# A change to a kernel

A Trainium2 kernel in raw Bass. Each change is traced through the code before it is run; then its result is given, and at the end why.

## The inputs

From the reference program:

~~~python
D_MODEL = 2048
BATCH = 1
SEQ = 256
DEPTH = 2
CHUNK = 64
EPS = 1e-6
D_POOL = D_MODEL // 2
POOL_WINDOWS = (2, 4, 8, 16)
N_POOL_GROUPS = len(POOL_WINDOWS)
POOL_GROUP = D_POOL // N_POOL_GROUPS
D_CONV = D_MODEL // 2
CONV_K = 31
D_AB_IN = D_POOL + 2 * D_CONV
D_SHORT = D_MODEL
SHORT_K = 3
D_FF = 4 * D_MODEL
N_EVEN = (DEPTH + 1) // 2
N_ODD = DEPTH // 2
DEPTH_2 = 1
N_ATT_HEADS = 8
HEAD_DIM = 128
ATT_WIDTH = N_ATT_HEADS * HEAD_DIM
MOBA_BLOCK = 256
MOBA_TOPK = 3
Q_CHUNK = 128
N_SGU_GROUPS = 8
SGU_GROUP_DIM = 128
SGU_WIDTH = N_SGU_GROUPS * SGU_GROUP_DIM
SGU_CHUNK = 128
IN_SPLITS = (ATT_WIDTH, ATT_WIDTH, ATT_WIDTH, ATT_WIDTH,
             SGU_WIDTH, SGU_WIDTH, SGU_WIDTH,
             D_MODEL, D_MODEL)
IN_WIDTH = 4 * ATT_WIDTH + 3 * SGU_WIDTH + 2 * D_MODEL
NEG_INF = -1e30
_drawn_inputs = setup_inputs
def setup_inputs(seed=0):
    out = dict(first_inputs(seed))
    for name, value in second_inputs(seed + 1).items():
        if name != "x":
            out[name + "_2"] = value
    return out
def setup_inputs(seed=0):
    import zlib
    import numpy as np
    out = dict(_drawn_inputs(seed))
    spreads = {}
    factors = {'ffn_pre_g': 2.84,
     'ffn_post_g': 3.299,
     'conv_ln_g': 4.443,
     'conv_ln_b': 5.141,
     'norm_g_2': 8.0,
     'q_norm_g_2': 30.011,
     'k_norm_g_2': 30.722,
     'sgu_norm_g_2': 27.69,
     'b_spatial_2': 5.959}
    for name, (base, spread) in spreads.items():
        noise = np.random.default_rng([zlib.crc32(name.encode()), seed]).standard_normal(out[name].shape)
        drawn = base * np.exp(spread * noise) if base else spread * noise
        out[name] = __import__('jax').numpy.asarray(drawn.astype(out[name].dtype))
    for name, factor in factors.items():
        out[name] = (out[name] * factor).astype(out[name].dtype)
    return out
~~~

## The kernel

This version passes the check below. Parts that the changes do not touch are left out, as marked.

~~~python
import numpy as np
import concourse.bass as bass
from concourse import mybir
from concourse.alu_op_type import AluOpType as ALU
from collections import namedtuple
from contextlib import ExitStack
F32 = mybir.dt.float32
F32R = mybir.dt.float32r
ACT = mybir.ActivationFunctionType
AXIS = mybir.AxisListType
P = 128
TOK = 256
NT = TOK // P
D = 2048
CH = 512
GK = CH // P
NG = D // CH
# ... lines 18 to 26 left out
HD = 128
HPC = CH // HD
SCALE = float(HD) ** -0.5
GELU_A = 0.044715
GELU_B = 2.0 * (2.0 / np.pi) ** 0.5
W_ATT = HEADS * HD
RAW_SLOTS = 3
SPLIT_SLOTS = 6
HELD = 4
AUX_BANKS = 4
# ... lines 37 to 43 stand in the diff
_at = 0
for _name, _n in (("mix_pre0", 16), ("mix_pre1", 16), ("ffn_pre0", 16), ("ffn_pre1", 16), ("pre2", 16),
                  ("pool_scale", 8), ("conv_b", 8), ("ln_g", 8), ("ln_b", 8), ("b_spatial", 8),
                  ("q_g", 1), ("k_g", 1)):
    ROWS[_name] = _at
    _at += _n
# ... lines 50 to 54 left out
FIRST_COL = COL_SHORT + SHORT_ROWS
N_PAR = FIRST_COL + 16
ROW_BLOCKS = (N_ROWS, CONV_ROWS, CONV_ROWS, SHORT_ROWS)
PRE_COL = (FIRST_COL, ROWS["ffn_pre0"], ROWS["mix_pre1"], ROWS["ffn_pre1"], ROWS["pre2"])
Chunk = namedtuple("Chunk", "w row0 nk col0 buf group0 halves by_token")
C_L0, C_M0, C_L1, C_M1, C_L2 = 0, 14, 62, 78, 126
N_CHUNKS = 160
# ... lines 62 to 65 left out
def chunk_table(t):
    table = [None] * N_CHUNKS
    def put(c, w, row0, nk, col0, buf, group0, halves, by_token=False):
        table[c] = Chunk(w, row0, nk, col0, buf, group0, halves, by_token)
    def pre(p):
# ... lines 71 to 95 left out
    for r, (part, j) in enumerate(((0, 0), (0, 1), (1, 0), (1, 1), (2, 0), (2, 1), (3, 0), (3, 1), (5, 0), (5, 1),
                                   (4, 0), (6, 0), (4, 1), (6, 1))):
        put(C_L2 + r, w, 0, 16, part * W_ATT + j * CH, "A", 0, pre(4))
    for n in range(NG):
        r = C_L2 + 14 + 4 * n
        put(r, w, 0, 16, 7 * W_ATT + n * CH, "A", 0, pre(4))
        put(r + 1, w, 0, 16, 7 * W_ATT + D + n * CH, "A", 0, pre(4))
        put(r + 2, t["w_proj_a_2"][0], 0, 8, n * CH, "B", 0, lambda g: ("ao", g))
        put(r + 3, t["w_proj_b_2"][0], 0, 8, n * CH, "B", 2, lambda g: ("zb", g - 2))
        put(C_L2 + 30 + n, t["w_out_2"][0], 0, 16, n * CH, "A", 0, lambda g: ("merged", g), n == NG - 1)
# ... lines 106 to 111 left out
ATT_RATE = 0.76
def att_tasks(r, i):
    step = 8 * (r - 8) + i
    return ATT_TASKS[int(ATT_RATE * step):int(ATT_RATE * (step + 1))] if 8 <= r < 14 else []
TAPS = [(j, k, b) for j in range(2) for k in range(CONV_K) for b in range(4)]
def taps_at(c, i):
    step = {2: 0, 3: 8, 4: 16, 5: 24, 6: 32, 7: 36, 8: 40}.get(c, -1) + i - 1
    return TAPS[TAPS_PER_STEP * step:TAPS_PER_STEP * (step + 1)] if 2 <= c <= 8 and step >= 0 else []
def pre_fills(p):
    return [("pre", p, g, tt) for tt in range(NT) for g in range(2)] + \
           [("pre", p, g, h) for g in range(2, NG) for h in range(2)]
def aux_order():
    two = range(2)
    yield from [("first",)]
    yield from [("pre", 0, g, h) for g in range(NG) for h in two]
    yield from [("rows",)]
    yield from [("vg", 0, h) for h in two]
    yield from [("vg", 1, h) for h in two]
    for j in two:
        yield from [("win", j, h) for h in two] + [("mix", j, h) for h in two]
    yield from [("ln", tt, h) for tt in two for h in two]
    yield from [("silu", j, h) for j in two for h in two]
    for layer in two:
        yield from pre_fills(1 + 2 * layer)
        yield from [("h", layer, b, j, h) for b in range(NB) for j in two for h in two]
        if layer == 0:
            yield from pre_fills(2)
            for j in range(NG):
                yield from [("cu", j, h) for h in two] + [("bg", j, h) for h in two]
# ... lines 141 to 162 left out
        self.sem, self.at, self.said = sem, {k: n + 1 for n, k in enumerate(keys)}, 0
    def of(self, *key):
        return self.at[key]
# ... lines 166 to 169 left out
def build(nc, t):
    ctx = ExitStack()
    with ctx:
        def sbuf(name, cols, dt=F32):
            return ctx.enter_context(nc.sbuf_tensor(name, [P, cols], dt))[:, :]
        def semaphore(name):
# ... lines 176 to 178 left out
        chunks = chunk_table(t)
        n_steps = [c.nk // STEP_K for c in chunks]
        STAGE = (0, C_M0, C_L1, C_M1, C_L2, N_CHUNKS)
        SEQ = []
        for first, end in zip(STAGE[:-1], STAGE[1:]):
# ... lines 184 to 189 left out
        STEPS = len(SEQ)
        POS = {step: s for s, step in enumerate(SEQ)}
        S0 = [POS[c, 0] for c in range(N_CHUNKS)] + [STEPS]
        S_END = [POS[c, n_steps[c] - 1] + 1 for c in range(N_CHUNKS)]
# ... lines 194 to 202 left out
        ident = sbuf("ident", P)
# ... lines 204 to 211 left out
        halves = {}
# ... lines 213 to 218 left out
        bank = [ctx.enter_context(nc.psum_tensor(f"bank{i}", [P, CH], F32))[:, :] for i in range(8)]
# ... lines 220 to 241 left out
        merged = acc
# ... lines 243 to 250 left out
        def par_col(name, k):
            at = (ROWS[name] if name in ROWS else name) + k
            return par[:, at:at + 1]
        raw_loaded = [semaphore(f"raw_loaded{i}") for i in range(RAW_SLOTS)]
        hi_made, lo_made, step_done = semaphore("hi_made"), semaphore("lo_made"), semaphore("step_done")
        x_loaded = [semaphore(f"x_loaded{i}") for i in range(NG)]
        par_loaded, first_loaded, pool_w_loaded = (semaphore(n) for n in ("par_loaded", "first_loaded", "pool_w_loaded"))
        gain_loaded, ws_loaded, sgu_loaded, out_written = (
            semaphore(n) for n in ("gain_loaded", "ws_loaded", "sgu_loaded", "out_written"))
        tiles = range(NT)
        two = range(2)
        by_token = [c for c in range(N_CHUNKS) if chunks[c].by_token]
        FINISH = [[10, 11, 12, 13], [down_chunk(0, NB - 1, n) for n in range(NG)],
                  [C_L1 + 12 + n for n in range(NG)], [down_chunk(1, NB - 1, n) for n in range(NG)]]
        def evicted_by(c):
# ... lines 266 to 273 left out
                    return "DVE"
            if c < C_M1:
                return "DVE" if (c - C_L1) % 3 == 1 else "ACT"
            r = c - C_L2
            if r < 14:
                return "DVE" if r in (6, 7, 11, 13) else "ACT"
# ... lines 280 to 286 stand in the diff
        sum_made = signal("sum_made", [(p, n, tt) for p in range(4) for n in range(NG) for tt in tiles])
        par_made = signal("par_made", [("first",)] + [("rows", b) for b in range(4)])
        hi_cast = signal("hi_cast", CAST)
        stat_made = signal("stat_made", [(p, tt) for p in range(5) for tt in tiles])
        conv_fed = signal("conv_fed", [("vg", j, h) for j in two for h in two] + [("cu", j, h) for j in range(NG) for h in two])
        tap_made = signal("tap_made", [tap for tap in TAPS if tap[2] >= 2])
# ... lines 293 to 303 left out
        lo_cast = signal("lo_cast", CAST)
        ROOTS = [("pre", 0), ("ln", 0), ("ln", 1)]
        for p in range(4):
            ROOTS += [("post", p, 0), ("post", p, 1), ("pre", p + 1)]
        ROOTS += [("qk", r) for r in range(4)] + [("vb", j) for j in two]
        total_made = signal("total_made", [k for k in ROOTS if k[0] in ("post", "qk", "vb", "ln")])
        mean_made = signal("mean_made", ROOTS)
        acc_made = signal("acc_made", [(p, n, tt) for p in range(4) for n in range(NG) for tt in tiles])
        x_made = signal("x_made", [(p, g, tt) for p in range(4) for gs in ((0, 1), (2, 3)) for g, tt in
# ... lines 313 to 330 left out
        set_up = signal("set_up", [("ident0",), ("ident",), ("half",), ("mask0",), ("mask1",), ("mask2",), ("pad",), ("spad",)])
# ... lines 332 to 345 left out
                    return sum_made.sem, sum_made.of(p, n, tt)
            took = act_took if evicted_by(c) == "ACT" else dve_took
            return took.sem, took.of(c, tt)
        def aux_done(key):
            kind = key[0]
            if kind == "first":
# ... lines 352 to 357 stand in the diff
                return conv_fed.sem, conv_fed.of(*key)
            said = {"win": pooled_made, "ln": ln_made, "silu": sig_made, "bg": y_made, "qk": qk_made, "ws": ws_made,
                    "sgu": sgu_made, "sc": masked, "pt": probs_made}
            if kind in said:
                return said[kind].sem, said[kind].of(*key[1:])
            return o_made.sem, o_made.of(key[1], 1)
# ... lines 364 to 375 left out
        def z_done(key):
            kind, rest = key[0], key[1:]
            if kind == "rows":
                return aux_filled.sem, aux_filled.of("rows")
            by_pe = {"v": "vg", "u": "win", "p": "mix", "c": "cu", "b": "bg", "qk": "qk", "ub": "zb", "h": "h", "ws": "ws"}
            if kind in by_pe:
                return aux_filled.sem, aux_filled.of(by_pe[kind], *rest, 1)
            if kind == "n":
                return aux_filled.sem, aux_filled.of("silu", 1, 1)
# ... lines 385 to 401 left out
        def aux_bank(*key):
            return bank[4 + AUX_N[key] % AUX_BANKS]
        def main_bank(c, tt):
            return bank[2 * (c % 2) + tt]
        def wait_chunk(e, c, tt):
            if chunks[c].by_token and tt == 0:
                e.wait_ge(tile0_done.sem, tile0_done.of(c))
            else:
                e.wait_ge(step_done, S_END[c])
# ... lines 411 to 420 left out
        def sync_program(e):
            def load_x(g):
                e.dma_start(x[:, :, g * CH:(g + 1) * CH], x_dram[:, :, g * CH:(g + 1) * CH]).then_inc(x_loaded[g], 16)
            def load_weights(n):
# ... lines 425 to 428 left out
                if n >= RAW_SLOTS:
                    e.wait_ge(lo_made, STEPS_PER_LOAD * (n - RAW_SLOTS + 1))
                e.dma_start(w_raw[:, slot, :].rearrange("p (k c) -> p k c", k=GK), src).then_inc(raw_loaded[slot], 16)
            def load_gain(p):
                src = (t["mix_post_g"][0], t["ffn_post_g"][0], t["mix_post_g"][1], t["ffn_post_g"][1])[p]
                if p == 0:
                    e.wait_ge(aux_filled.sem, aux_filled.of("win", 1, 1))
# ... lines 436 to 477 left out
            e.wait_ge(out_written, 16 * NG * NT)
# ... lines 479 to 481 left out
        def since(c, i, before):
            return POS[c, i] - S_END[before]
        def split_to(e, one, at, s):
            while at[0] <= min(s, STEPS - 1):
                one(e, at[0])
                at[0] += 1
        def split_steps(e, stage, one, at):
            first, end = S0[STAGE[stage]], S_END[STAGE[stage + 1] - 1]
# ... lines 490 to 496 stand in the diff
        def split_hi(e, s):
            n, part = divmod(s, STEPS_PER_LOAD)
            raw = w_raw[:, n % RAW_SLOTS, part * STEP_K * CH:(part + 1) * STEP_K * CH]
            if part == 0:
                e.wait_ge(raw_loaded[n % RAW_SLOTS], 16 * (n // RAW_SLOTS + 1))
            if s >= SPLIT_SLOTS:
                e.wait_ge(step_done, s - SPLIT_SLOTS + 1)
            e.activation(w_hi[:, s % SPLIT_SLOTS, :], raw, ACT.Copy).then_inc(hi_made, 1)
        def split_lo(e, s):
            n, part = divmod(s, STEPS_PER_LOAD)
            raw = w_raw[:, n % RAW_SLOTS, part * STEP_K * CH:(part + 1) * STEP_K * CH]
            slot = s % SPLIT_SLOTS
            e.wait_ge(hi_made, s + 1)
            e.tensor_tensor(w_lo[:, slot, :], raw, w_hi[:, slot, :].bitcast(F32), ALU.subtract).then_inc(lo_made, 1)
        def step_matmuls(e, c, i, which, done):
            ch, s = chunks[c], POS[c, i]
            hi, lo = halves[ch.buf]
            slot, n = s % SPLIT_SLOTS, n_steps[c]
            for k in range(STEP_K):
                kt = GK * ch.group0 + i * STEP_K + k
                wh, wl = (v[:, slot, k * CH:(k + 1) * CH] for v in (w_hi, w_lo))
                for tt in which:
                    tok = slice(tt * P, (tt + 1) * P)
                    ps = main_bank(c, tt)
                    first, last = i == 0 and k == 0, i == n - 1 and k == STEP_K - 1
                    e.matmul(ps, lo[:, kt, tok], wh, start=first, stop=False)
                    e.matmul(ps, hi[:, kt, tok], wl, start=False, stop=False)
# ... lines 524 to 538 stand in the diff
                    e.wait_ge(sem, value)
        def matmul_steps(e, stage):
            first, end = S0[STAGE[stage]], S_END[STAGE[stage + 1] - 1]
            for s in range(first + (HELD if stage > 0 else 0), end - HELD):
                c, i = SEQ[s]
                wait_step(e, c, i, tiles)
                step_matmuls(e, c, i, tiles, step_done)
                yield c, i
        def pe_program(e):
            def aux_begin(*key):
                n = AUX_N[key]
                if n >= AUX_BANKS:
                    sem, value = aux_done(aux[n - AUX_BANKS])
                    e.wait_ge(sem, value)
                return aux_bank(*key)
            def turn(src, *key):
                for h in two:
                    view = aux_begin(*key, h).rearrange("p (k t) -> p k t", k=2)
                    for k in two:
                        for tt in tiles:
                            f = (2 * h + k) * P
                            ins = e.transpose(view[:, k, tt * P:(tt + 1) * P], src(tt, slice(f, f + P)), ident)
                    ins.then_inc(aux_filled(*key, h), 1)
            def turn_x(p, g):
                if p == 0:
                    e.wait_ge(x_loaded[g], 16)
                else:
                    e.wait_ge(x_made.sem, x_made.of(p - 1, g, 1))
                turn(lambda tt, f: x[:, tt, g * CH + f.start:g * CH + f.stop], "pre", p, g)
            def turn_tile(p, g, tt):
                e.wait_ge(x_made.sem, x_made.of(p - 1, g, tt))
                b4 = aux_begin("pre", p, g, tt)
                for k in range(GK):
                    f = g * CH + k * P
                    ins = e.transpose(b4[:, k * P:(k + 1) * P], x[:, tt, f:f + P], ident)
                ins.then_inc(aux_filled("pre", p, g, tt), 1)
            def held_steps(c, which, done=None):
                for i in range(n_steps[c] - HELD, n_steps[c]):
                    wait_step(e, c, i, which)
                    step_matmuls(e, c, i, which, done if done is not None else tile0_done(c) if i == n_steps[c] - 1 else None)
            def boundary(p):
                c, f = STAGE[p] - 1, STAGE[p]
                held_steps(c, (0,))
# ... lines 582 to 596 stand in the diff
            e.wait_ge(first_loaded, 16)
            e.transpose(aux_begin("first")[:, 0:16], first_rows, ident[0:16, 0:16]).then_inc(aux_filled("first"), 1)
            turn_x(0, 0)
            for c, i in matmul_steps(e, 0):
                if c == 0 and i in (0, 2, 4):
                    turn_x(0, 1 + i // 2)
                if (c, i) == (0, 5):
                    e.wait_ge(par_loaded, 16 * 13)
                    b4 = aux_begin("rows")
                    for b, n in enumerate(ROW_BLOCKS):
                        ins = e.transpose(b4[:, b * P:b * P + n], rows[0:n, b * P:(b + 1) * P], ident[0:n, 0:n])
                    ins.then_inc(aux_filled("rows"), 1)
# ... lines 609 to 612 left out
                if (c, i) in ((5, 1), (6, 0)):
                    windows(e, aux_begin, c - 5)
                if (c, i) in ((5, 2), (6, 1)):
                    mix_pooled(e, aux_begin, c - 5)
                if (c, i) in ((8, 3), (9, 0)):
# ... lines 618 to 621 left out
                    for h in two:
                        b4 = aux_begin("ln", tt, h)
                        for b in range(4):
                            ins = e.transpose(b4[:, b * P:(b + 1) * P], conv_out[:, 4 * h + b, tt * P:(tt + 1) * P], ident)
                        ins.then_inc(aux_filled("ln", tt, h), 1)
# ... lines 627 to 646 left out
            for c, i in matmul_steps(e, 4):
# ... lines 648 to 654 left out
                if (r, i) == (5, 3):
                    e.wait_ge(ws_kept.sem, ws_kept.of())
                    raw = z_flat[z_slot("ws")].rearrange("p (g c) -> p g c", g=HEADS)
                    for h in two:
                        b4 = aux_begin("ws", h)
                        for g in range(4):
                            ins = e.transpose(b4[:, g * P:(g + 1) * P], raw[:, 4 * h + g, :], ident)
                        ins.then_inc(aux_filled("ws", h), 1)
                if (r, i) in ((11, 1), (13, 1)):
# ... lines 664 to 666 left out
                    for tt in tiles:
                        b4 = aux_begin("sgu", j, tt)
                        for k in range(HPC):
                            g = HPC * j + k
                            ins = e.matmul(b4[:, k * HD:(k + 1) * HD], ws_T[:, g, :], vg[:, tt, g * HD:(g + 1) * HD],
                                           start=True, stop=True)
                        ins.then_inc(aux_filled("sgu", j, tt), 1)
# ... lines 674 to 685 left out
        def windows(e, aux_begin, j):
# ... lines 687 to 689 left out
            for h in two:
                g = 2 * j + h
                view = aux_begin("win", j, h).rearrange("p (k t) -> p k t", k=2)
                for k in two:
                    f = slice((2 * h + k) * P, (2 * h + k + 1) * P)
                    e.matmul(view[:, k, :], z[:, u, 0, f], band0[:, g, :], start=True, stop=False)
                    ins = e.matmul(view[:, k, P:], z[:, u, 1, f], band1[:, g, :], start=False, stop=True)
                ins.then_inc(aux_filled("win", j, h), 1)
        def mix_pooled(e, aux_begin, j):
            e.wait_ge(pool_w_loaded, 16)
            pooled = z_flat[z_slot("p", j)].rearrange("p (c t) -> p c t", c=GK)
            for h in two:
# ... lines 702 to 704 left out
                for e_ in two:
                    for k in two:
                        ins = e.matmul(view[:, e_, :], pool_w[:, g, k, e_ * P:(e_ + 1) * P], pooled[:, 2 * h + k, :],
                                       start=k == 0, stop=k == 1)
                ins.then_inc(aux_filled("mix", j, h), 1)
# ... lines 710 to 719 left out
        def pe_attention(e, aux_begin, turn, task, h):
            if task == "scores":
# ... lines 722 to 724 left out
                e.matmul(ps[:, TOK:3 * P], q_T[:, h, 0:P], k_T[:, h, 0:P], start=True,
                         stop=True).then_inc(aux_filled("sc", h), 1)
            elif task == "turn":
                b4 = aux_begin("pt", h)
                e.wait_ge(exp_made.sem, exp_made.of(h))
                for b in range(3):
                    ins = e.transpose(b4[:, b * P:(b + 1) * P], scores[:, h % 2, b * P:(b + 1) * P], ident)
                ins.then_inc(aux_filled("pt", h), 1)
            elif task == "values":
                b4 = aux_begin("av", h)
# ... lines 735 to 739 left out
                e.matmul(b4[:, HD:2 * HD], probs_T[:, P:2 * P], v_tok[:, 1, c], start=False,
                         stop=True).then_inc(aux_filled("av", h), 1)
            elif task == "out":
                e.wait_ge(o_made.sem, o_made.of(HPC * h + HPC - 1, 1))
                turn(lambda tt, f: att[:, tt, h * CH + f.start:h * CH + f.stop], "ao", h)
        def act_program(e):
            at = [0]
            def scaled(c, out, func=ACT.Copy, free=None):
                e.wait_ge(root_made.sem, root_made.of("pre", layer_of(c)))
# ... lines 749 to 751 left out
                for tt in tiles:
                    wait_chunk(e, c, tt)
                    e.activation(out(tt), main_bank(c, tt), func,
                                 scale=rs(layer_of(c))[:, tt:tt + 1]).then_inc(act_took(c, tt), 1)
# ... lines 756 to 758 left out
            def hi_scaled(buf, kt, gains, *key):
                view = aux_bank(*key).rearrange("p (k t) -> p k t", k=2)
                e.wait_ge(aux_filled.sem, aux_filled.of(*key))
                e.activation(halves[buf][0][:, kt, :], view[:, 0, :], ACT.Copy, scale=gains[0])
                e.activation(halves[buf][0][:, kt + 1, :], view[:, 1, :], ACT.Copy, scale=gains[1]).then_inc(hi_cast(*key), 1)
            def hi_x(p, g):
                for h in two:
                    kt = GK * g + 2 * h
                    hi_scaled("A", kt, [par_col(PRE_COL[p], kt + k) for k in two], "pre", p, g, h)
            def hi_tile(p, g, tt):
                e.wait_ge(aux_filled.sem, aux_filled.of("pre", p, g, tt))
                for k in range(GK):
# ... lines 771 to 777 stand in the diff
                    kt = GK * group + 2 * h
                    e.wait_ge(aux_filled.sem, aux_filled.of(*key, h))
                    e.activation(halves[buf][0][:, kt:kt + 2, :], view, ACT.Copy).then_inc(hi_cast(*key, h), 1)
            def statistics(p):
                for tt in tiles:
                    if p == 0:
                        for g in range(NG):
                            e.wait_ge(x_loaded[g], 16)
                    else:
                        e.wait_ge(x_made.sem, x_made.of(p - 1, NG - 1, tt))
                    e.activation(acc[:, tt, :], x[:, tt, :], ACT.Square,
                                 accum_out=cols(NT, "ss", p)[:, tt:tt + 1]).then_inc(stat_made(p, tt), 1)
            def squares(p, n, tt):
                e.wait_ge(acc_made.sem, acc_made.of(p, n, tt))
                e.activation(main_bank(FINISH[p][n], tt), acc[:, tt, n * CH:(n + 1) * CH], ACT.Square,
                             accum_out=cols(NT * NG, "post", p)[:, tt * NG + n:tt * NG + n + 1]).then_inc(sum_made(p, n, tt), 1)
            def copy_acc(c, n):
                for tt in tiles:
                    wait_chunk(e, c, tt)
                    e.activation(acc[:, tt, n * CH:(n + 1) * CH], main_bank(c, tt), ACT.Copy).then_inc(act_took(c, tt), 1)
# ... lines 798 to 811 stand in the diff
                    hi_x(p, 2)
                if (c, i) == (STAGE[p] + 1, 2):
                    hi_x(p, 3)
                if (c, i) == (STAGE[p], 4):
                    statistics(p)
            e.wait_ge(aux_filled.sem, aux_filled.of("first"))
            e.activation(par[:, FIRST_COL:FIRST_COL + 16], aux_bank("first")[:, 0:16], ACT.Copy).then_inc(par_made("first"), 1)
            e.wait_ge(par_made.sem, par_made.of("first"))
            hi_x(0, 0)
            for s in range(STEPS_PER_LOAD):
                split_hi(e, s)
                at[0] += 1
            for c, i in split_steps(e, 0, split_hi, at):
                last = i == n_steps[c] - 1
                if c < 4 and last:
                    to_z(c, ACT.Sigmoid if c % 2 else ACT.Copy, "g" if c % 2 else "v", c // 2)
                if c in (4, 5) and last:
                    to_z(c, ACT.Copy, "u", c - 4)
# ... lines 830 to 836 left out
                if (c, i) == (0, 5):
                    e.wait_ge(aux_filled.sem, aux_filled.of("rows"))
                    col = 0
                    for b, n in enumerate(ROW_BLOCKS):
                        e.activation(par[:, col:col + n], aux_bank("rows")[:, b * P:b * P + n],
                                     ACT.Copy).then_inc(par_made("rows", b), 1)
# ... lines 843 to 845 left out
                if (c, i) in ((2, 1), (4, 1)):
                    j = (c - 2) // 2
                    e.wait_ge(set_up.sem, set_up.of("pad"))
                    for h in two:
                        b = GK * j + 2 * h
                        e.wait_ge(aux_filled.sem, aux_filled.of("vg", j, h))
                        e.activation(conv_in[:, b:b + 2, PAD:], aux_bank("vg", j, h).rearrange("p (k t) -> p k t", k=2),
                                     ACT.Copy).then_inc(conv_fed("vg", j, h), 1)
                if (c, i) in ((5, 1), (6, 0)):
# ... lines 855 to 858 left out
                    for h in two:
                        e.wait_ge(aux_filled.sem, aux_filled.of("win", j, h))
                        e.activation(pooled[:, 2 * h:2 * h + 2, :], aux_bank("win", j, h).rearrange("p (k t) -> p k t", k=2),
                                     ACT.Copy).then_inc(pooled_made(j, h), 1)
                if (c, i) in ((5, 2), (6, 1)):
                    j = c - 5
                    for h in two:
                        kt = 4 * j + 2 * h
# ... lines 867 to 875 left out
            for c, i in split_steps(e, 2, split_hi, at):
# ... lines 877 to 897 left out
                if part == 0 and 0 < j <= NG and i == 1:
                    for h in two:
                        kt = GK * (j - 1) + 2 * h
# ... lines 901 to 906 left out
            for c, i in split_steps(e, 4, split_hi, at):
# ... lines 908 to 919 left out
                                     (lo_cast.sem, lo_cast.of("bg", NG - 1, 1)))
# ... lines 921 to 946 left out
                if r in (9, 10, 11, 13) and i == 0:
                    s = z_slot("gelu", r - 1)
                    e.wait_ge(cubic_made.sem, cubic_made.of(r - 1, 1))
                    e.activation(z[:, s, :, :], z[:, s, :, :], ACT.Sigmoid,
                                 scale=float(GELU_B)).then_inc(sigmoid_made("gelu", r - 1), 1)
# ... lines 952 to 957 left out
                for task, h in att_tasks(r, i):
                    if task == "exp":
                        for n, part in enumerate((scores[:, h % 2, TOK:3 * P], scores[:, h % 2, 0:TOK])):
                            e.wait_ge(bias_made.sem, bias_made.of(h))
                            ins = e.activation(part, part, ACT.Exp, bias=cols(2, "bias", h)[:, n:n + 1], scale=SCALE,
# ... lines 963 to 976 left out
        def act_tap(e, j, k, b):
# ... lines 978 to 986 left out
            e.activation(tap_slots[n % TAP_SLOTS], src, ACT.Copy, scale=w).then_inc(tap_made(j, k, b), 1)
# ... lines 988 to 991 left out
        def act_silu(e, j):
            for h in two:
# ... lines 994 to 996 left out
                for k in two:
                    b = GK * j + 2 * h + k
                    ins = e.activation(s[:, k, :], view[:, k, :], ACT.Sigmoid, scale=par_col("ln_g", b), bias=par_col("ln_b", b))
                ins.then_inc(sig_made(j, h), 1)
            for h in two:
                kt = GK * (2 + j) + 2 * h
                e.wait_ge(silu_made.sem, silu_made.of(j, h))
                e.activation(halves["B"][0][:, kt:kt + 2, :], silu_parts(h)[0], ACT.Copy).then_inc(hi_cast("silu", j, h), 1)
# ... lines 1005 to 1023 left out
        def act_square(e, src, ready, kind, j):
# ... lines 1025 to 1029 left out
            e.activation(z[:, z_slot(*key), :, :], src, ACT.Square).then_inc(square_made(kind, j), 1)
        def act_sigmoids(e, r, out, free):
            sem, value = free
            e.wait_ge(sem, value)
            for tt in tiles:
                wait_chunk(e, C_L2 + r, tt)
                e.activation(out(tt), main_bank(C_L2 + r, tt), ACT.Sigmoid,
                             scale=rs(4)[:, tt:tt + 1]).then_inc(sigmoid_made(r, tt), 1)
        def act_gelu(e, r, out, free):
# ... lines 1039 to 1041 left out
            for tt in tiles:
                wait_chunk(e, C_L2 + r, tt)
                f = rs(4)[:, tt:tt + 1]
                e.activation(out[:, tt, :], main_bank(C_L2 + r, tt), ACT.Copy, scale=f)
                e.activation(w[:, tt, :], main_bank(C_L2 + r, tt), ACT.Square, scale=f).then_inc(act_took(C_L2 + r, tt), 1)
        def dve_program(e):
            at = [0]
            def mean(sums, n, *key):
                e.tensor_scalar(cols(sums.shape[-1], "mean", *key), sums, 1.0 / n, EPS, ALU.mult,
                                ALU.add).then_inc(mean_made(*key), 1)
            def lo_scaled(buf, kt, gains, *key):
                hi, lo = halves[buf]
                view = aux_bank(*key).rearrange("p (k t) -> p k t", k=2)
                e.wait_ge(hi_cast.sem, hi_cast.of(*key))
                for k in two:
                    ins = e.scalar_tensor_tensor(lo[:, kt + k, :], view[:, k, :], gains[k], hi[:, kt + k, :].bitcast(F32),
                                                 ALU.mult, ALU.subtract)
                ins.then_inc(lo_cast(*key), 1)
            def lo_x(p, g):
                for h in two:
                    kt = GK * g + 2 * h
# ... lines 1063 to 1074 stand in the diff
                    kt = GK * group + 2 * h
                    e.wait_ge(hi_cast.sem, hi_cast.of(*key, h))
                    e.tensor_tensor(lo[:, kt:kt + 2, :], aux_bank(*key, h).rearrange("p (k t) -> p k t", k=2),
                                    hi[:, kt:kt + 2, :].bitcast(F32), ALU.subtract).then_inc(lo_cast(*key, h), 1)
            def statistics(p):
                e.wait_ge(stat_made.sem, stat_made.of(p, 1))
                mean(cols(NT, "ss", p), D, "pre", p)
# ... lines 1082 to 1092 left out
            def settle(p, tt):
                total = cols(1, "posttotal", p, tt)
                e.wait_ge(sum_made.sem, sum_made.of(p, NG - 1, tt))
                e.reduce_sum(total, cols(NT * NG, "post", p)[:, tt * NG:(tt + 1) * NG], axis=AXIS.X).then_inc(
                    total_made("post", p, tt), 1)
                e.wait_ge(total_made.sem, total_made.of("post", p, tt))
                mean(total, D, "post", p, tt)
            def update(p, g, tt):
                c = slice(g * CH, (g + 1) * CH)
                e.wait_ge(root_made.sem, root_made.of("post", p, tt))
                e.wait_ge(gained.sem, gained.of(p, g, tt))
                e.scalar_tensor_tensor(x[:, tt, c], acc[:, tt, c], cols(1, "postroot", p, tt), x[:, tt, c], ALU.mult,
                                       ALU.add).then_inc(x_made(p, g, tt), 1)
            def finish_last(p, n, alone=False):
                for tt in tiles:
                    finish(p, n, tt, alone)
            def boundary(p, alone=False):
                f = S0[STAGE[p]]
# ... lines 1111 to 1132 stand in the diff
                if (c, i) == (STAGE[p] + 1, 2):
                    lo_x(p, 3)
                if (c, i) == (STAGE[p], 4):
                    statistics(p)
            lo_x(0, 0)
            for s in range(STEPS_PER_LOAD):
                split_lo(e, s)
                at[0] += 1
            for c, i in split_steps(e, 0, split_lo, at):
# ... lines 1142 to 1148 left out
                if (c, i) in ((5, 2), (6, 1)):
                    j = c - 5
                    for h in two:
                        kt = 4 * j + 2 * h
                        lo_scaled("B", kt, [par_col("pool_scale", kt + k) for k in two], "mix", j, h)
# ... lines 1154 to 1163 left out
            for c, i in split_steps(e, 2, split_lo, at):
                j, part = divmod(c - C_L1, 3)
                n = c - C_L1 - 12
                if j < NG and part == 1 and i == n_steps[c] - 1:
                    s = z_slot("c", j)
                    e.wait_ge(act_took.sem, act_took.of(c - 1, 1))
                    for tt in tiles:
                        wait_chunk(e, c, tt)
                        e.scalar_tensor_tensor(z[:, s, tt, :], main_bank(c, tt), rs(2)[:, tt:tt + 1], z[:, s, tt, :],
                                               ALU.mult, ALU.mult).then_inc(dve_took(c, tt), 1)
# ... lines 1174 to 1178 left out
                if part == 0 and 0 < j <= NG and i == 1:
                    for h in two:
                        y = short_out[:, 2 * h:2 * h + 2, :]
                        e.wait_ge(aux_filled.sem, aux_filled.of("bg", j - 1, h))
                        e.wait_ge(short_made.sem, short_made.of(j - 1, SHORT_K - 1, GK - 1))
                        e.tensor_tensor(y, aux_bank("bg", j - 1, h).rearrange("p (k t) -> p k t", k=2), y,
                                        ALU.mult).then_inc(y_made(j - 1, h), 1)
                        kt = GK * (j - 1) + 2 * h
                        e.wait_ge(hi_cast.sem, hi_cast.of("bg", j - 1, h))
                        e.tensor_tensor(halves["B"][1][:, kt:kt + 2, :], y, halves["B"][0][:, kt:kt + 2, :].bitcast(F32),
                                        ALU.subtract).then_inc(lo_cast("bg", j - 1, h), 1)
# ... lines 1190 to 1265 left out
        def dve_silu(e, j):
            for h in two:
                a, _ = silu_parts(h)
                view = aux_bank("silu", j, h).rearrange("p (k t) -> p k t", k=2)
                e.wait_ge(aux_filled.sem, aux_filled.of("silu", j, h))
                if j > 0:
                    e.wait_ge(lo_cast.sem, lo_cast.of("silu", j - 1, h))
                for k in two:
                    b = GK * j + 2 * h + k
                    ins = e.tensor_scalar(a[:, k, :], view[:, k, :], par_col("ln_g", b), par_col("ln_b", b), ALU.mult, ALU.add)
                ins.then_inc(affine_made(j, h), 1)
            for h in two:
                a, s = silu_parts(h)
                kt = GK * (2 + j) + 2 * h
                e.wait_ge(sig_made.sem, sig_made.of(j, h))
                e.tensor_tensor(a, a, s, ALU.mult).then_inc(silu_made(j, h), 1)
                e.wait_ge(hi_cast.sem, hi_cast.of("silu", j, h))
# ... lines 1283 to 1306 left out
                e.wait_ge(lo_cast.sem, lo_cast.of("bg", j - 1, 1))
# ... lines 1308 to 1322 left out
        def dve_proj(e, r):
# ... lines 1324 to 1326 left out
            for tt in tiles:
# ... lines 1328 to 1330 left out
                if part == 2:
                    e.wait_ge(aux_filled.sem, aux_filled.of("sc", HEADS - 1))
                    e.tensor_tensor(out, main_bank(c, tt), z[:, s, tt, :], ALU.mult).then_inc(dve_took(c, tt), 1)
                else:
                    e.tensor_tensor(z[:, s, tt, :], main_bank(c, tt), z[:, s, tt, :], ALU.mult).then_inc(dve_took(c, tt), 1)
# ... lines 1336 to 1340 left out
        def dve_head_sums(e, mean, kind, j):
            sums = cols(NT * HPC, "headsums", kind, j)
            e.wait_ge(square_made.sem, square_made.of(kind, j))
            e.reduce_sum(sums.rearrange("p (t h) -> p t h", t=NT),
                         z[:, z_slot(kind + "_tmp", j), :, :].rearrange("p t (h c) -> p t h c", h=HPC),
                         axis=AXIS.X).then_inc(total_made(kind, j), 1)
            e.wait_ge(total_made.sem, total_made.of(kind, j))
            mean(sums, HD, kind, j)
        def dve_head_scale(e, src, kind, j):
            factors = cols(NT * HPC, "root", kind, j)
            e.wait_ge(root_made.sem, root_made.of(kind, j))
            for tt in tiles:
                v3 = src[:, tt, :].rearrange("p (h c) -> p h c", h=HPC)
                f3 = factors[:, tt * HPC:(tt + 1) * HPC].unsqueeze(2).to_broadcast([P, HPC, HD])
                ins = e.tensor_tensor(v3, v3, f3, ALU.mult)
            ins.then_inc(normed(kind, j), 1)
        def dve_sgu(e, j):
            u = z_slot("ub", j)
            e.wait_ge(gelu_made.sem, gelu_made.of(10 + 2 * j))
            for tt in tiles:
                b4 = aux_bank("sgu", j, tt)
                e.wait_ge(aux_filled.sem, aux_filled.of("sgu", j, tt))
                for k in range(HPC):
                    o = z[:, u, tt, k * HD:(k + 1) * HD]
                    ins = e.scalar_tensor_tensor(o, b4[:, k * HD:(k + 1) * HD], par_col("b_spatial", HPC * j + k), o,
                                                 ALU.add, ALU.mult)
                ins.then_inc(sgu_made(j, tt), 1)
        def dve_attention(e, task, h):
            s = scores[:, h % 2, :]
            parts = (s[:, TOK:3 * P], s[:, 0:TOK])
            if task == "scores":
                top = cols(2, "top", h)
                e.wait_ge(set_up.sem, set_up.of("mask2"))
                e.wait_ge(aux_filled.sem, aux_filled.of("sc", h))
                if h >= 2:
                    e.wait_ge(aux_filled.sem, aux_filled.of("pt", h - 2))
                e.tensor_tensor(s, aux_bank("sc", h)[:, 0:3 * P], mask, ALU.add).then_inc(masked(h), 1)
# ... lines 1378 to 1381 left out
                e.tensor_scalar(cols(2, "bias", h), top, -SCALE, None, ALU.mult).then_inc(bias_made(h), 1)
            elif task == "exp":
                e.wait_ge(exp_made.sem, exp_made.of(h))
                e.reciprocal(cols(2, "inv", h), cols(2, "total", h)).then_inc(inv_made(h), 1)
            elif task == "values":
                c = slice(h * HD, (h + 1) * HD)
                e.wait_ge(aux_filled.sem, aux_filled.of("av", h))
                e.wait_ge(inv_made.sem, inv_made.of(h))
                for n in two:
                    e.scalar_tensor_tensor(att[:, n, c], aux_bank("av", h)[:, n * HD:(n + 1) * HD],
                                           cols(2, "inv", h)[:, n:n + 1], att[:, n, c], ALU.mult, ALU.mult).then_inc(o_made(h, n), 1)
        def pool_program(e):
            def root(n, name, *key):
                out = cols(n, name, *key[1:]) if name != "root" else cols(n, "root", *key)
                e.wait_ge(mean_made.sem, mean_made.of(*key))
                e.tensor_tensor(out, cols(n, "mean", *key), neg_half[:, 0:n], ALU.pow).then_inc(root_made(*key), 1)
            def gain(p, n, tt):
                out, c = acc[:, tt, n * CH:(n + 1) * CH], slice(n * CH, (n + 1) * CH)
                e.wait_ge(gain_loaded, 16 * (p + 1))
                e.wait_ge(sum_made.sem, sum_made.of(p, n, tt))
                e.tensor_tensor(out, out, gain_row[:, c], ALU.mult).then_inc(gained(p, n, tt), 1)
            def finish(p):
# ... lines 1404 to 1413 stand in the diff
            e.affine_select(out=ident, in_=ident, compare_op=ALU.not_equal, fill=1.0, base=0, pattern=[[-1, P]],
                            channel_multiplier=1).then_inc(set_up("ident"), 1)
            e.memset(neg_half, -0.5).then_inc(set_up("half"), 1)
            e.memset(mask, 0.0).then_inc(set_up("mask0"), 1)
            e.wait_ge(set_up.sem, set_up.of("mask0"))
            for n in (1, 2):
# ... lines 1420 to 1424 left out
            for g, w in enumerate(WINDOWS):
                for v, width, edge in ((band0[:, g, :], TOK, True), (band1[:, g, :], P, False)):
                    ins = e.memset(v, 1.0 / w)
                    ins.then_inc(band_steps, 1)
                    said += 1
                    e.wait_ge(band_steps, said)
                    if edge:
                        for tok in range(w - 1):
                            e.memset(v[:, tok:tok + 1], 1.0 / (tok + 1)).then_inc(band_steps, 1)
# ... lines 1434 to 1443 left out
                    e.tensor_tensor(v[:, 0:P], v[:, 0:P], ident, ALU.subtract).then_inc(band_made, 1)
            e.wait_ge(set_up.sem, set_up.of("half"))
            root(NT, "rs", "pre", 0)
            for j in two:
                v, g = z_slot("v", j), z_slot("g", j)
                for tt in tiles:
                    e.wait_ge(act_took.sem, act_took.of(2 * j + 1, tt))
                    e.tensor_tensor(z[:, v, tt, :], z[:, v, tt, :], z[:, g, tt, :], ALU.mult).then_inc(gated(j, tt), 1)
# ... lines 1452 to 1461 left out
            e.wait_ge(lo_cast.sem, lo_cast.of("silu", 1, 1))
# ... lines 1463 to 1473 left out
            for j in two:
# ... lines 1475 to 1477 left out
                for tt in tiles:
                    v3 = vg[:, tt, j * CH:(j + 1) * CH].rearrange("p (h c) -> p h c", h=HPC)
                    e.tensor_tensor(v3, v3, row, ALU.mult).then_inc(vg_made(j, tt), 1)
            for j in two:
                u, s = z_slot("ub", j), z_slot("zb_tmp", j)
                for tt in tiles:
                    e.wait_ge(sgu_made.sem, sgu_made.of(j, tt))
                    e.wait_ge(dve_took.sem, dve_took.of(C_L2 + 11 + 2 * j, tt))
                    e.tensor_tensor(z[:, u, tt, :], z[:, u, tt, :], z[:, s, tt, :], ALU.mult).then_inc(zb_gated(j, tt), 1)
# ... lines 1487 to 1540 left out
~~~

## The check

Each version is built for the chip and then run in the instruction-level simulator with its race detector on. The run must end, and the outputs must be finite and agree with the reference within bounds. A version can fail by a data race, a semaphore race, a deadlock, NaN or inf, wrong values, a read of memory that it has not written, or a refusal by the build. The simulator fills memory that was never written with NaN and refuses most reads of bytes that still belong to an earlier tile.

## Change 1, to the kernel above

~~~diff
--- before.py
+++ after.py
@@ -37,7 +37,7 @@
 Z_SLOTS = 3
 TAP_SLOTS = 5
 STEP_K = 2
-AHEAD = SPLIT_SLOTS - 1
+AHEAD = 3
 SCRATCH = 1024
 TAPS_PER_STEP = 6
 ROWS = {}
@@ -280,7 +280,12 @@
             return "ACT" if r < 30 and (r - 14) % 4 < 2 else "DVE"
         aux = list(aux_order())
         AUX_N = {k: n for n, k in enumerate(aux)}
-        CAST = [k for k in aux if k[0] in ("pre", "mix", "silu", "h", "bg", "ao", "zb", "merged")]
+        CAST = []
+        for k in aux:
+            if k[0] == "pre" and k[1] > 0 and k[2] < 2:
+                CAST += [k + (h,) for h in two]
+            elif k[0] in ("pre", "mix", "silu", "h", "bg", "ao", "zb", "merged"):
+                CAST.append(k)
         tile0_done = signal("tile0_done", [(c,) for c in by_token])
         aux_filled = signal("aux_filled", aux)
         act_took = signal("act_took", [(c, tt) for c in range(N_CHUNKS) if evicted_by(c) == "ACT" for tt in tiles])
@@ -352,6 +357,8 @@
                 return par_made.sem, par_made.of("first")
             if kind == "rows":
                 return par_made.sem, par_made.of("rows", 3)
+            if kind == "pre" and key[1] > 0 and key[2] < 2:
+                return lo_cast.sem, lo_cast.of(*key, 1)
             if kind in ("pre", "mix", "h", "ao", "zb", "merged"):
                 return lo_cast.sem, lo_cast.of(*key)
             if kind in ("vg", "cu"):
@@ -490,7 +497,7 @@
             for s in range(first, end - HELD):
                 upto = s + AHEAD
                 if stage > 0 and s < first + HELD:
-                    upto = min(upto, first + AHEAD)
+                    upto = min(upto, first + SPLIT_SLOTS - 1)
                 split_to(e, one, at, min(upto, end + SPLIT_SLOTS - HELD - 1))
                 yield SEQ[s]
             split_to(e, one, at, end + SPLIT_SLOTS - HELD - 1)
@@ -524,15 +531,14 @@
                     ins = e.matmul(ps, hi[:, kt, tok], wh, start=False, stop=last)
             if done is not None:
                 ins.then_inc(done, 1)
-        def halves_key(c, g, tt):
+        def halves_key(c, i, tt):
+            g = chunks[c].group0 + i * STEP_K // GK
             key = chunks[c].halves(g)
-            return key + ((tt,) if key[0] == "pre" and key[1] > 0 and g < 2 else (1,))
+            return key + ((tt, i % 2) if key[0] == "pre" and key[1] > 0 and g < 2 else (1,))
         def wait_step(e, c, i, which):
-            ch, s = chunks[c], POS[c, i]
-            e.wait_ge(lo_made, s + 1)
-            if i % 2 == 0:
-                g = ch.group0 + i * STEP_K // GK
-                e.wait_ge(lo_cast.sem, max(lo_cast.of(*halves_key(c, g, tt)) for tt in which))
+            e.wait_ge(lo_made, POS[c, i] + 1)
+            if i % 2 == 0 or i < HELD:
+                e.wait_ge(lo_cast.sem, max(lo_cast.of(*halves_key(c, i, tt)) for tt in which))
             if i == 0 and c >= 2:
                 for tt in which:
                     sem, value = taken(c - 2, tt)
@@ -582,15 +588,17 @@
                 for i in range(n_steps[c] - HELD, n_steps[c]):
                     if i == n_steps[c] - 1:
                         turn_tile(p, 0, 0)
+                        turn_tile(p, 1, 0)
                     step_matmuls(e, c, i, (1,), step_done)
-                for tt in tiles:
-                    if tt == 1:
+                for i in range(HELD):
+                    if i == HELD - 1:
                         turn_tile(p, 0, 1)
-                    for i in range(HELD):
-                        if i == 2:
-                            turn_tile(p, 1, tt)
-                        wait_step(e, f, i, (tt,))
-                        step_matmuls(e, f, i, (tt,), step_done if tt == 1 else None)
+                    wait_step(e, f, i, (0,))
+                    step_matmuls(e, f, i, (0,), None)
+                turn_tile(p, 1, 1)
+                for i in range(HELD):
+                    wait_step(e, f, i, (1,))
+                    step_matmuls(e, f, i, (1,), step_done)
             def turn_z(slot, *key):
                 turn(lambda tt, f: z[:, slot, tt, f], *key)
             e.wait_ge(set_up.sem, set_up.of("ident"))
@@ -771,7 +779,8 @@
                     kt = GK * g + k
                     ins = e.activation(halves["A"][0][:, kt, tt * P:(tt + 1) * P], aux_bank("pre", p, g, tt)[:, k * P:(k + 1) * P],
                                        ACT.Copy, scale=par_col(PRE_COL[p], kt))
-                ins.then_inc(hi_cast("pre", p, g, tt), 1)
+                    if k % 2 == 1:
+                        ins.then_inc(hi_cast("pre", p, g, tt, k // 2), 1)
             def hi_plain(buf, group, *key):
                 for h in two:
                     view = aux_bank(*key, h).rearrange("p (k t) -> p k t", k=2)
@@ -798,14 +807,12 @@
             def boundary(p):
                 f = S0[STAGE[p]]
                 squares(p - 1, NG - 1, 0)
-                split_to(e, split_hi, at, f + 2)
+                split_to(e, split_hi, at, f + 3)
                 hi_tile(p, 0, 0)
-                split_to(e, split_hi, at, f + 3)
+                hi_tile(p, 1, 0)
                 squares(p - 1, NG - 1, 1)
-                hi_tile(p, 1, 0)
-                split_to(e, split_hi, at, f + 4)
+                split_to(e, split_hi, at, f + 5)
                 hi_tile(p, 0, 1)
-                split_to(e, split_hi, at, f + 5)
                 hi_tile(p, 1, 1)
             def early(p, c, i):
                 if (c, i) == (STAGE[p] + 1, 0):
@@ -1063,12 +1070,14 @@
                     lo_scaled("A", kt, [par_col(PRE_COL[p], kt + k) for k in two], "pre", p, g, h)
             def lo_tile(p, g, tt):
                 hi, lo = halves["A"]
-                e.wait_ge(hi_cast.sem, hi_cast.of("pre", p, g, tt))
                 for k in range(GK):
+                    if k % 2 == 0:
+                        e.wait_ge(hi_cast.sem, hi_cast.of("pre", p, g, tt, k // 2))
                     kt, tok = GK * g + k, slice(tt * P, (tt + 1) * P)
                     ins = e.scalar_tensor_tensor(lo[:, kt, tok], aux_bank("pre", p, g, tt)[:, k * P:(k + 1) * P],
                                                  par_col(PRE_COL[p], kt), hi[:, kt, tok].bitcast(F32), ALU.mult, ALU.subtract)
-                ins.then_inc(lo_cast("pre", p, g, tt), 1)
+                    if k % 2 == 1:
+                        ins.then_inc(lo_cast("pre", p, g, tt, k // 2), 1)
             def lo_plain(buf, group, *key):
                 hi, lo = halves[buf]
                 for h in two:
@@ -1111,22 +1120,21 @@
                 finish(p - 1, NG - 1, 0, alone)
                 settle(p - 1, 0)
                 update(p - 1, 0, 0)
+                update(p - 1, 1, 0)
                 split_to(e, split_lo, at, f + 2)
                 lo_tile(p, 0, 0)
-                update(p - 1, 1, 0)
                 finish(p - 1, NG - 1, 1, alone)
-                split_to(e, split_lo, at, f + 3)
                 lo_tile(p, 1, 0)
                 settle(p - 1, 1)
                 update(p - 1, 0, 1)
+                split_to(e, split_lo, at, f + 3)
+                update(p - 1, 1, 1)
                 lo_tile(p, 0, 1)
-                update(p - 1, 1, 1)
-                split_to(e, split_lo, at, f + 4)
                 lo_tile(p, 1, 1)
                 for g in (2, 3):
+                    split_to(e, split_lo, at, f + 2 + g)
                     for tt in tiles:
                         update(p - 1, g, tt)
-                    split_to(e, split_lo, at, f + 5)
             def early(p, c, i):
                 if (c, i) == (STAGE[p] + 1, 0):
                     lo_x(p, 2)
@@ -1404,10 +1412,12 @@
                 for n in range(NG - 1):
                     for tt in tiles:
                         gain(p, n, tt)
-                for tt in tiles:
-                    root(1, "postroot", "post", p, tt)
-                for tt in tiles:
-                    gain(p, NG - 1, tt)
+                root(1, "postroot", "post", p, 0)
+                e.wait_ge(lo_made, S0[STAGE[p + 1]] + 3)
+                gain(p, NG - 1, 0)
+                root(1, "postroot", "post", p, 1)
+                e.wait_ge(x_made.sem, x_made.of(p, 1, 1))
+                gain(p, NG - 1, 1)
                 root(NT, "rs", "pre", p + 1)
             e.memset(ident, 0.0).then_inc(set_up("ident0"), 1)
             e.wait_ge(set_up.sem, set_up.of("ident0"))
~~~

### Trace

1. Hunks in order.
- `AHEAD` goes from 5 to 3.
- `CAST` gives each `("pre", p>0, g<2, tt)` two keys, one per half.
- `aux_done` uses half 1 for those keys.
- `split_steps` caps at `first + SPLIT_SLOTS - 1`.
- `halves_key` and `wait_step` pick the half by `i % 2` and also wait on odd steps when `i < HELD`.
- The PE boundary turns (1,0) before the last held step and moves (0,1) and (1,1).
- ACT `hi_tile` increments after k=1 and k=3, and the ACT boundary is reordered.
- DVE `lo_tile` waits and increments per half, and the DVE boundary is reordered.
- Pool `finish` gains waits on `lo_made` and `x_made`.

2. Key order of the split signals. `pre_fills` gives (g,tt) = (0,0), (1,0), (0,1), (1,1). `CAST` doubles each into halves 0 and 1. `hi_tile` and `lo_tile` are called in exactly that order, and k=1 gives half 0 while k=3 gives half 1. Keys with g = 2 or 3 keep their (g,h) form. `x_made` is updated in the old order (0,0), (1,0), (0,1), (1,1), then g=2 and g=3, so its count keeps its meaning. The Pool root order (post 0, post 1, pre) also matches `ROOTS`.

3. Does PE wait for the right bytes? With STEP_K=2 and GK=4, step i=0 reads kt 0,1 (g=0, half 0), i=1 reads kt 2,3 (half 1), i=2 reads kt 4,5, and i=3 reads kt 6,7. `i < HELD` makes i=1 and i=3 wait too. At i=4, g=2 and the key ends in 1, covering the whole group. For later chunks of the stage the max over tiles selects tile 1. Every operand is covered.

4. Can the boundary deadlock? Let f be the stage's first step. Both splitters arrive having made f+1, from `end + SPLIT_SLOTS - HELD - 1`. ACT does squares for tile 0, then splits through f+3, which needs `step_done >= f-2`. PE finishes held steps f-4 to f-2 for tile 1 before it stops at the turns, giving f-1, so this is met. `turn_tile(p,0,0)` and `turn_tile(p,1,0)` need `x_made` (0,0) and (1,0). DVE makes both before its split to f+2, after `tile0_done` and the post root for tile 0.

5. Pool waits for `lo_made >= f+3`. DVE's `split_to(f+2)` produces exactly f+3, and the updates before it need only gains for n=0 and n=1, issued earlier. The second Pool wait, `x_made (p,1,1)`, follows root post 1. DVE needs that root for `update(0,1)` and `update(1,1)`, and neither needs a gain for n=3. `update(3,0)` and `update(3,1)` come afterwards. No cycle.

6. Remaining PE boundary. Tile 0 step i=3 needs `lo_made` f+4 and `turn_tile(0,1)`. DVE performs `update(0,1)` and then the split to f+3, with `hi_made` f+4 already made. `turn_tile(1,1)` needs `update(1,1)`, which comes next. ACT's split to f+5 needs `step_done >= f`, reached by held step f-1 on tile 1. DVE's later splits f+4 and f+5 find `hi_made` f+6. This closes.

7. The smaller `AHEAD`. At yield s the splitters have made s+3, so PE can run step s and beyond before a body at s waits on it. For s = f to f+3 the slices through f+5 already exist from the boundary. The final split still reaches end+1. The step-slot guard `step_done >= s-5` is unchanged. Some stage bodies are left out; the printed ones wait for work at their own step or an earlier one.

8. Aux bank reuse by the earlier `turn_tile(p,1,0)`. It waits on the fill four earlier. Those are the previous stage's casts, which its held steps already require. `("pre",p,2,0)` waits for half 1 of (0,0), after all reads. This closes too.

9. Now the split inside one PSUM bank. `turn_tile` fills one aux bank with four 128-column transposes. `aux_bank("pre", p, g, tt)` is the same whole bank for both halves: 4 x 128 fp32 = 2 KiB. ACT reads columns 0-127 and 128-255, increments `hi_cast(...,0)`, and goes straight on to read columns 256-383 and 384-511. DVE's `lo_tile` now waits only for `hi_cast.of("pre", p, g, tt, 0)` at k=0, then runs `scalar_tensor_tensor` with columns 0-127 of that bank as input. Is there anything that holds DVE until ACT's k=2 and k=3 have ended?

10. Test with (g,tt) = (0,0) at the first boundary. ACT has no wait inside its k loop. DVE has none between half 0's increment and its k=0 and k=1 reads; its next wait, on half 1, stands before k=2. So ACT reads at k=2,3 and DVE reads at k=0,1 are unordered, on the same bank and all four quadrants. The removed line `e.wait_ge(hi_cast.sem, hi_cast.of("pre", p, g, tt))` stood for completion of all four ACT reads. DVE is likely already waiting in `lo_tile`, so overlap is to be expected.

11. Are disjoint columns or two reads harmless? The Trainium skill, "PSUM — Partial Sum Buffer", says that ScalarE and VectorE on one bank and quadrant at once raise the collision error, reads against reads included and disjoint columns included, and that colliding readers mostly get wrong data. The hi and lo bytes in SBUF are ordered correctly, so only the bank itself is in conflict. The pattern repeats for all four tiles at every boundary p=1 to 4. Elsewhere the printed aux users pass a whole bank between ACT and DVE, as `hi_scaled` then `lo_scaled` do.

12. Weighing. The signals, splits and Pool waits line up, and no deadlock or stale operand was found. The one fault found is the unordered ACT and DVE access to one PSUM bank, met first at `lo_tile(1, 0, 0)`. The remaining doubt is whether the check treats two reads of disjoint columns as a conflict. The forecast is a PSUM bank conflict.

Verdict before the run: it fails with a data race (chance of passing: 40 in 100).

### Result

The version failed with a data race.

~~~text
PsumBankConflict: PSUM bank conflict (core 0): DVE READ(bank6) and the earlier Activation READ(bank6) both use PSUM bank 6, partitions 0-31, and nothing orders them: the earlier instruction is Activation instruction #290 and engine DVE is only synchronized with Activation instructions through #288.
Prior Instruction I-1668 : ACT Activation out=[dt.float32r@A_hi_set+768:[[4096, 128], [1, 128]]] in=[dt.float32@bank6_set+384:[[512, 128], [1, 128]], 0, dt.float32@par_set+35:[[434, 128], [1, 1]], 0] func=ActivationFunctionType.Copy  update:S[hi_cast]++1
Current Instruction I-5294 : DVE TensorScalarPtr wait:S[hi_cast]>=17 out=[dt.float32r@A_lo_set:[[4096, 128], [1, 128]]] in=[dt.float32@bank6_set:[[512, 128], [1, 128]], dt.float32@par_set+32:[[434, 128], [1, 1]], dt.float32@A_hi_set:[[4096, 128], [1, 128]]] op0=AluOpType.mult reverse0=False op1=AluOpType.subtract reverse1=False apply_transpose=False is_tensor_scalar_addr=False is_scalar_tensor_tensor=True is_tensor_tensor_scan=False negate_second_output=False 
~~~

## Trying a fix

Steps 9 and 10 found this fault: `hi_cast>=17`, half 0 of `("pre", 1, 0, 0)`, covers Activation #288, while #290, the k=3 read at `bank6+384`, stays unordered. `lo_tile` must wait for half 1 before its first bank read; `lo_cast` can stay split.

~~~diff
--- before.py
+++ after.py
@@ -1071,7 +1071,6 @@
             def lo_tile(p, g, tt):
                 hi, lo = halves["A"]
+                e.wait_ge(hi_cast.sem, hi_cast.of("pre", p, g, tt, 1))
                 for k in range(GK):
-                    if k % 2 == 0:
-                        e.wait_ge(hi_cast.sem, hi_cast.of("pre", p, g, tt, k // 2))
                     kt, tok = GK * g + k, slice(tt * P, (tt + 1) * P)
                     ins = e.scalar_tensor_tensor(lo[:, kt, tok], aux_bank("pre", p, g, tt)[:, k * P:(k + 1) * P],
~~~

Half 1 is incremented by the k=3 activation, so all four ACT reads end before DVE touches the bank, for every tile and boundary. ACT has no wait between the halves, so no cycle is added, and the next `hi_tile` reads another aux bank. Counts and the split `lo_cast` stay unchanged. The remaining risk is a fault hidden behind this one, in the reordered boundary or in left-out bodies under the smaller `AHEAD`. A pass is expected. Chance of passing: 84 in 100.

The patched version passed the check.

The simulator run confirms that the half 1 wait closes the reported conflict and that no further fault shows at the boundaries; the patched version was not run on a chip. The patch cures the fault. It gives up the overlap of DVE's k=0 and k=1 with ACT's k=2 and k=3, so no printed wait asks for the half 0 key of a `hi_tile` in `hi_cast`; `lo_cast` stays split. No hunk was tested alone.

## Why change 1 failed

By the message and the Trainium skill's page "PSUM — Partial Sum Buffer", ACT and DVE may not use one bank and quadrant together. Before the change, the wait ahead of `lo_tile`'s loop stood for all four ACT reads. By the same page a chip is harmed if the reads overlap: a collision error, and colliding readers mostly get wrong data. This is not run.

The trace in hindsight. The forecast was right. Steps 9 to 11 decided it and hold; step 12 named the place, `lo_tile(1, 0, 0)`.

Step 8 is false at p=1 and p=3 in "Those are the previous stage's casts". The fill four before `("pre", 1, 1, 0)` is `("silu", 0, 1)`, and `aux_done` releases it through `"silu": sig_made`, not through a cast semaphore. The fill four before `("pre", 3, 1, 0)` is `("cu", 3, 1)`, which is not in `CAST` and is released through `conv_fed`. No consequence was seen.

The result settles the doubt in step 12: the check treats two reads of disjoint columns as a conflict. The patched version keeps the splits, boundary order and Pool waits of steps 4 to 7, so no deadlock lay there in the simulator. Step 7 rested partly on left-out stage bodies.

To carry over. When a hand-off between two of TensorE, ScalarE and VectorE is split into finer signals, check whether accesses that are now unordered share a PSUM bank and quadrant: ordered SBUF bytes and disjoint columns do not protect it, even when both engines only read.
